# A change to a kernel

A Trainium2 kernel in Tile. Each change is traced through the code before it is run; then its result is given, and at the end why.

## The inputs

From the reference program:

~~~python
D_MODEL = 1024
BATCH = 1
SEQ = 256
DEPTH = 2
CTX_LEN = 256
GRID_W = 64
MLA_HEADS = 8
MLA_NOPE = 64
MLA_ROPE = 32
MLA_V = 64
MLA_QK = MLA_NOPE + MLA_ROPE
Q_LORA = 768
KV_LORA = 256
NA_HEADS = 8
NA_DIM = 64
NA_KH = 8
NA_KW = 16
D_FF = 4 * D_MODEL
N_BRANCH = 2
ROPE_BASE = 10000.0
ROPE_PAIRS = MLA_ROPE // 4
EPS = 1e-6
Q_BLOCK = 128
OFF_CQ = N_BRANCH * D_MODEL
OFF_CKV = OFF_CQ + Q_LORA
OFF_KR = OFF_CKV + KV_LORA
OFF_NA = OFF_KR + MLA_ROPE
IN_COLS = OFF_NA + 3 * NA_HEADS * NA_DIM
N_MEM = 256
GROUP_WIDTH = 512
D_MIX = 4 * GROUP_WIDTH
NORM_EPS = 1e-6
RET_HEADS = 4
RET_HEAD_DIM = 128
RET_CHUNK = 128
SSD_HEADS = 8
SSD_HEAD_DIM = 64
SSD_GROUPS = 2
SSD_STATE = 128
SSD_CONV = 4
SSD_CHUNK = 128
SSD_BC = SSD_GROUPS * SSD_STATE
SSD_CONV_DIM = GROUP_WIDTH + 2 * SSD_BC
SSD_NORM_GROUP = GROUP_WIDTH // SSD_GROUPS
DT_MIN = 1e-3
DT_MAX = 1e-1
A_INIT_MIN = 1.0
A_INIT_MAX = 16.0
SB_HEADS = 4
SB_HEAD_DIM = 128
SB_BLOCK = 128
MEM_HEADS = 4
MEM_HEAD_DIM = 128
def setup_inputs(seed=0):
    out = dict(first_inputs(seed))
    for name, value in second_inputs(seed + 1).items():
        if name != "x":
            out[name + "_2"] = value
    return out
def setup_inputs(seed=0):
    import zlib
    import numpy as np
    out = dict(_drawn_inputs(seed))
    spreads = {}
    factors = {'g_qa': 8.0,
     'g_mla_q': 8.0,
     'g_mla_k': 8.0,
     'g_na_q': 8.0,
     'g_na_k': 8.0,
     'rpb': 8.0,
     'pre_norm_g_2': 2.781,
     'post_norm_g_2': 4.782,
     'conv_b_2': 4.294,
     'd_skip_2': 200.0,
     'ssd_norm_g_2': 18.338,
     'mem_norm_g_2': 8.0}
    for name, (base, spread) in spreads.items():
        noise = np.random.default_rng([zlib.crc32(name.encode()), seed]).standard_normal(out[name].shape)
        drawn = base * np.exp(spread * noise) if base else spread * noise
        out[name] = jnp.asarray(drawn.astype(out[name].dtype))
    for name, factor in factors.items():
        out[name] = (out[name] * factor).astype(out[name].dtype)
    return out
~~~

## The kernel

This version passes the check below. Parts that the changes do not touch are left out, as marked.

~~~python
import numpy as np
import concourse.bass as bass
import concourse.tile as tile
from concourse import bacc as _bacc
from concourse import mybir
from concourse.bass_utils import run_bass_kernel_spmd
F32 = mybir.dt.float32
F32R = mybir.dt.float32r
I32 = mybir.dt.int32
AF = mybir.ActivationFunctionType
ALU = mybir.AluOpType
AX = mybir.AxisListType
PSUM = bass.MemoryType.PSUM
P = 128
EPS = 1e-6
WMAX = 1088
# ... lines 17 to 25 left out
PIECES = (2, 1, 1, 2, 1)
FIN = (3250, 3500, 1500, 700)
POST = (4000, 400)
# ... lines 29 to 34 stand in the diff
        self.n = 0
        self.fill = []
        self.bg = []
        self.credit = 0
        self.early = None
        self.pieces = 1
    def tl(self, pool, shape, dt, tag, bufs=None):
        self.n += 1
        kw = {} if bufs is None else {"bufs": bufs}
        return pool.tile(list(shape), dt, tag=tag, name=f"{tag}_{self.n}", **kw)
    def psum(self, tag, bufs):
        return self.tl(self.pp, [P, 512], F32, tag, bufs)
    def acc(self):
        return self.psum("acc", 3)
    def tp(self):
        return self.psum("tp", 3)
    def sc(self):
        return self.psum("s", 2)
    def mm(self, out, lhsT, rhs, start=True, stop=True):
        self.nc.tensor.matmul(out, lhsT, rhs, start=start, stop=stop)
    def mm3(self, out, a, b, start, stop):
# ... lines 56 to 61 stand in the diff
        self.nc.vector.scalar_tensor_tensor(out, a, s, b, op0, op1)
    def ts(self, out, a, s1, s2, op0, op1=None):
        if op1 is None:
# ... lines 65 to 67 left out
    def act(self, out, a, f, **kw):
        self.nc.scalar.activation(out, a, f, **kw)
    def copy(self, out, a):
        self.act(out, a, AF.Copy)
    def split(self, hi, lo, src):
        self.act(hi, src, AF.Copy)
        self.tt(lo, src, hi, ALU.subtract)
    def scaled(self, hi, lo, x, g):
        self.act(hi, x, AF.Identity, scale=g)
# ... lines 77 to 88 stand in the diff
        hi = self.tl(self.wp, [P, WMAX], F32R, "whi", 3)
        lo = self.tl(self.wp, [P, WMAX], F32R, "wlo", 3)
        m = self.pieces
        for c in range(m):
            c = slice(n * c // m, n * (c + 1) // m)
            self.split(hi[:, c], lo[:, c], raw[:, c])
        return hi, lo
    def hook(self, n=1):
        for _ in range(n):
            if self.fill:
                self.fill.pop(0)()
    def step(self, ns):
        self.credit += ns
        while self.credit > 0 and self.bg:
            d = next(self.bg[0], None)
            if d is None:
# ... lines 105 to 110 left out
    def run(self, gen):
        for _ in gen:
# ... lines 113 to 115 left out
    def weave(self, threads, depth, ns, pieces=1):
        self.pieces = pieces
        threads, active = list(threads), []
        while threads or active:
            if threads and len(active) < depth:
                active.append(threads.pop(0))
# ... lines 122 to 128 left out
    def gemm_a(self, *args, **kw):
        self.run(self.gen_a(*args, **kw))
    def gen_s(self, src, kts, xs, t, evac, fill=0, m=1, lock=False):
# ... lines 132 to 142 stand in the diff
                        evac(o, acc)
                    yield 1.25 * t
        self.hook(fill)
    def gen_a(self, srcs, kpc, cols, xs, tiles, evac, fill=0, lock=False, ready=None, alloc=None, late=0):
        ws = []
        for w in ready or [self.load_w(s, kpc * cols) for s in srcs]:
            ws.append([x[:, : kpc * cols].rearrange("p (k c) -> p k c", k=kpc) for x in w])
        last = len(srcs) * kpc - 1
        for i in range(0, len(tiles), 2):
            grp = tiles[i : i + 2]
            accs = [(alloc or self.acc)()[:, :cols] for _ in grp]
            order = [(c, t, acc, k) for c in range(len(ws)) for t, acc in zip(grp, accs) for k in range(kpc)]
# ... lines 155 to 159 left out
            for c, t, acc, k in order:
                w, kk = ws[c], c * kpc + k
                xa = (xs[kk][0][:, t[0] : t[0] + P], xs[kk][1][:, t[0] : t[0] + P])
                self.mm3(acc, xa, (w[0][:, k, :], w[1][:, k, :]), kk == 0, kk == last)
                if kk == last:
# ... lines 165 to 167 left out
    def rsqrt(self, src, shape, mul, add):
        nc, pool = self.nc, self.sp
        n = int(np.prod(shape[1:]))
        def t(dt=F32):
            x = self.tl(pool, [P, 32], dt, "rs", 10)[:, :n]
            return x.rearrange("p (a b) -> p a b", a=shape[1]) if len(shape) == 3 else x
        v, y, q, w = t(), t(), t(), t()
        self.ts(v, src, mul, add, ALU.mult, ALU.add)
# ... lines 176 to 180 left out
        self.stt(y, w, 1.875, y, ALU.add, ALU.mult)
        self.tt(q, y, y, ALU.mult)
        self.stt(q, q, -0.5, v, ALU.mult, ALU.mult)
        self.stt(y, q, 1.5, y, ALU.add, ALU.mult)
        return y
    def tok_sum(self, s, t):
        ps = self.tp()
        for i in range(t // P):
            self.mm(ps[:, i : i + 1], s[:, i * P : (i + 1) * P], self.ones[:, 0:1])
        return ps[:, : t // P]
    def spread(self, y, nt):
        dg = self.tl(self.sp, [P, 512], F32, "tmp", 3)[:, : nt * P]
        self.tt(
            dg.rearrange("p (a b) -> p a b", a=nt),
            self.ident.unsqueeze(1).to_broadcast([P, nt, P]),
            y.unsqueeze(2).to_broadcast([P, nt, P]),
# ... lines 197 to 199 left out
        self.mm(ps, self.ones, dg)
        return ps
    def squares(self, xs, t):
        s = None
        for i, x in enumerate(xs):
            q = self.tl(*((self.sp, [P, 512], F32, "sq", 2) if self.early is None else (self.early, [P, 512], F32, "sq0", 6)))
            q = q[:, :t]
            if i % 2 == 0 or i == len(xs) - 1:
# ... lines 208 to 210 left out
            if s is None:
# ... lines 212 to 215 left out
    def rms(self, xs, t, dim, lead=(0, 0), rest=1.0e9):
        s = self.squares(xs, t)
# ... lines 218 to 224 left out
    def gain(self, x, k, groups, new):
        v = new()
        for c0, c1, sa, _ in groups:
            self.act(v[:, c0:c1], x[:, c0:c1], AF.Identity, scale=sa[:, k : k + 1])
        return v
# ... lines 230 to 240 stand in the diff
                self.tt(u, v, r, ALU.mult)
            for c0, c1, _, sb in groups:
# ... lines 243 to 251 stand in the diff
        nc = self.nc
        st = self.tl(self.sp, [P, 4], F32, "st", 8)
        nc.vector.tensor_reduce(st[:, 0:1], s[:, :nk], axis=AX.X, op=ALU.max, negate=True)
        b = st[:, 0:1]
        if scale != 1.0:
            self.ts(st[:, 3:4], b, scale, None, ALU.mult)
            b = st[:, 3:4]
        p = self.tl(self.sp, [P, 512], F32, "p", 3)[:, :nk]
        self.act(p, s[:, :nk], AF.Exp, bias=b, scale=scale, accum_out=st[:, 1:2])
# ... lines 261 to 263 left out
    def turn(self, p, nk, dst):
# ... lines 265 to 267 left out
        self.copy(dst, tp.rearrange("p (a b) -> p a b", a=nk // P))
    def ada_chunk(self, l, m, kt):
# ... lines 270 to 274 left out
        for r in range(rs):
            y, g = self.ada_sum[:, r, :], self.sil[:, kt, r : r + 1]
            if kt == 0:
                self.act(y, raw, AF.Identity, scale=g)
            else:
                self.stt(y, raw, g, y, ALU.mult, ALU.add)
        if kt == 7:
            acc = self.acc()
            for r in range(rs):
                for g in range(4):
                    self.mm(
# ... lines 286 to 288 left out
            e = self.tl(self.sp, [P, 512], F32, "tmp", 3)[:, :256]
            self.copy(e, acc[:, :256])
# ... lines 291 to 293 left out
            bias = self.col1(l, 16 + 8 * m, 8).rearrange("p (g b) -> p b g", b=2)
# ... lines 295 to 306 left out
    def build(self):
        tc, nc, a = self.tc, self.nc, self.a
        with (
            tc.tile_pool(name="cp", bufs=1) as cp,
            tc.tile_pool(name="wp", bufs=3) as wp,
            tc.tile_pool(name="hp", bufs=16) as hp,
            tc.tile_pool(name="sp", bufs=2) as sp,
            tc.tile_pool(name="pp", bufs=2, space=PSUM) as pp,
            tc.tile_pool(name="dp", bufs=1, space=bass.MemoryType.DRAM) as dp,
        ):
# ... lines 317 to 341 left out
            with tc.tile_pool(name="s0", bufs=1) as s0:
# ... lines 343 to 347 left out
                xs = [x0[:, k, :] for k in range(8)]
                self.start(s0, xs)
            self.attention(0)
            with tc.tile_pool(name="xp", bufs=1) as xp:
# ... lines 352 to 355 left out
                with tc.tile_pool(name="mk", bufs=1) as mk:
# ... lines 357 to 361 left out
    def start(self, s0, xs):
        nc, a = self.nc, self.a
        mods = self.mods[0]
# ... lines 365 to 367 left out
        accs = [self.acc() for _ in range(3)] + [self.sc() for _ in range(2)]
        h = [self.pair(self.hp, "h", 512, 16) for _ in range(8)]
        fr, ra, raws, ws = {}, {}, {}, {}
# ... lines 371 to 418 left out
        def scale(k):
# ... lines 420 to 487 left out
        self.h, self.accs = h, accs
# ... lines 489 to 505 left out
    def memory(self, l, h, kv, keys, values, base=0):
# ... lines 507 to 519 left out
        for g in range(2 if values else 0):
            ws = [load(self.a["w_memv"][l, g, i]).rearrange("p (k c) -> p k c", k=4) for i in range(2)]
# ... lines 522 to 532 left out
    def groups1(self, l):
        mods = self.mods[l]
# ... lines 535 to 538 left out
    def attention(self, l):
        tc, nc, a = self.tc, self.nc, self.a
        last = l == 1
        tq = 256 if last else 512
        q0 = 512 - tq
        qts = [2, 3] if last else [0, 1, 2, 3]
        with tc.tile_pool(name=f"at{l}", bufs=2) as ap:
# ... lines 546 to 565 left out
            with tc.tile_pool(name=f"p1{l}", bufs=1) as p1:
                h = self.h
                hq = [(u[:, q0:], v[:, q0:]) for u, v in h]
                def lowrank(base, n, hx, t, gcol, accs=()):
# ... lines 570 to 586 left out
                    def finish():
# ... lines 588 to 593 left out
                        for k in range(n):
                            hi, lo = self.pair(ap, "A", t, self.na_bufs)
# ... lines 596 to 602 left out
                _, fkv = lowrank(6, 2, h, 512, 70, self.accs[:2])
# ... lines 604 to 610 left out
            with tc.tile_pool(name=f"ml{l}", bufs=1) as mp:
# ... lines 612 to 615 left out
                g = self.tl(self.sp, [P, 1], F32, "gqk", 2)
                self.stt(g, self.col1(l, 72, 1), 96**-0.5, self.col1(l, 73, 1), ALU.mult, ALU.mult)
                self.bg = [self.later(na_group, i) for i in (2, 3, 4, 5)]
                threads = []
                for hp in range(4):
                    def prep(hp=hp):
                        normed(hp)
                        out = []
                        for j in range(2):
                            c = slice((2 * hp + j) * 96, (2 * hp + j) * 96 + 96)
                            out.append(
# ... lines 627 to 632 left out
                    threads += self.attend(
                        y, hp, prep, [0, 0], 96, qts,
                        lambda t, j, hp=hp: v[:, t, (2 * hp + j) * 64 : (2 * hp + j) * 64 + 64],
# ... lines 636 to 638 left out
            with tc.tile_pool(name=f"th{l}", bufs=1) as thp:
                self.ada_pool = thp
                def gate(o, dst):
                    t = self.tl(thp, [P, tq], F32, "th", 16)
                    dst.append(t)
                    def ev(_, acc):
                        self.act(t, acc, AF.Tanh, scale=0.5)
                    return self.gen_s(a["w_s1"][l, o], range(8), hq, tq, ev, fill=1)
                th1, th2 = [], []
                for o in range(8):
# ... lines 649 to 654 stand in the diff
                        a["w_mla_o"][l, c], range(4), y, tq,
                        lambda o, acc, c=c: ev1(o, acc, c), m=2, fill=1,
                    )
                self.na_prep(l, na, qts)
                g = self.tl(self.sp, [P, 1], F32, "gqk", 2)
                self.tt(g, self.col1(l, 74, 1), self.col1(l, 75, 1), ALU.mult)
                yn = [None] * 4
                self.bg = [self.later(gate, 16 + o, th2) for o in range(8)]
                threads = []
                for hp in range(4):
                    def prep(hp=hp):
                        c = slice(hp * P, hp * P + P)
# ... lines 667 to 670 left out
                        bias = []
                        for j in range(2):
                            b = self.tl(ap, [P, 2, 256], F32, "bias", 2)
                            nc.sync.dma_start(b, a["rpb"][l, 2 * hp + j])
                            bias.append(b)
                        return [qk, qk], bias
                    threads += self.attend(
                        yn, hp, prep, [0, 64], 64, qts,
                        lambda t, j, hp=hp: na["v", t][:, hp * P + j * 64 : hp * P + j * 64 + 64],
                    )
                self.weave(threads, DEPTH[1], NA_NS[l], PIECES[1])
                self.flush()
# ... lines 683 to 693 stand in the diff
                        lambda o, acc, c=c: ev2(o, acc, c), m=2, fill=1, lock=c == 0,
                    )
                self.m = m
    def mla_proj(self, l, q, k, v, kr, cq, ckv, qts, q0):
        nc, a = self.nc, self.a
        sp = self.sp
        for g in range(3):
            self.gemm_a(
                [a["w_uq"][l, g, i] for i in range(2)], 3, 256, cq,
                [(t * P - q0, t) for t in qts],
                lambda t, acc, g=g: self.copy(q[:, t - qts[0], g * 256 : g * 256 + 256], acc),
            )
        def ev(t, acc, c):
            if c == 0:
                self.copy(
# ... lines 709 to 711 left out
            else:
                self.copy(v[:, t, :], acc)
# ... lines 714 to 760 left out
        kk = st[:, 1, :].rearrange("p (t h) -> p t h", t=4)
# ... lines 762 to 784 left out
    def na_prep(self, l, na, qts):
        nc, sp = self.nc, self.sp
# ... lines 787 to 800 left out
    def qk_t(self, d, qs, ks, g, qts):
        nc = self.nc
        out = []
        for which, src, tiles in (("q", qs, qts), ("k", ks, range(4))):
# ... lines 805 to 808 left out
            hi = self.tl(self.ap, [P, 512], F32R, "qk", 8)
            lo = self.tl(self.ap, [P, 512], F32R, "qk", 8)
# ... lines 811 to 817 left out
    def attend(self, dst, hp, prep, r0, d, qts, vsel):
        t = 256 if len(qts) == 2 else 512
        bias = r0[0] != r0[1]
# ... lines 821 to 849 left out
        def reduce(lat):
# ... lines 851 to 854 left out
            for kt in range(n):
                for j in range(2):
                    self.mm(
                        yp[64 * j : 64 * j + 64], vsel(kt, j), st[lat, j][:, kt, :], kt == 0, kt == n - 1
                    )
            c = slice(t - 256, t) if lat else slice(0, 256)
            hi, lo = dst[hp]
            self.split(hi[:, c], lo[:, c], yp)
        out = [start()]
        for lat in (True, False):
            tiles = [i for i in qts if (i >= 2) == lat]
            if tiles:
                both = [(0, 1)] if r0[0] != r0[1] else [(0,), (1,)]
                out += [item(lat, js, i, tok) for js in both for i, tok in enumerate(tiles)]
                out.append(reduce(lat))
        return out
    def ffn(self, l, t):
        tc, nc, a = self.tc, self.nc, self.a
        x, m, mods = self.x, self.m, self.mods[l]
        t0 = 512 - t
        groups = [(256 - t0, 512 - t0, 0)] + ([(0, 256, 1)] if t == 512 else [])
        xs = [x[:, k, t0:] for k in range(8)]
        gt = self.tl(self.sp, [P, 2, 8], F32, "ga", 2)
        rs = 2 - l
        self.ts(gt[:, :rs, :], mods[:, 2, :rs, :], 0.5, None, ALU.mult)
        with tc.tile_pool(name=f"ff{l}", bufs=1) as fp:
            self.ada_pool = fp
            mh = [self.tl(fp, [P, 256], F32, "memh", 8) for _ in range(8)]
            lazy = self.memory_h(mh, l)
            next(lazy)
            kv = self.tl(fp, [P, 2048 if l == 0 else 1024], F32, "kv")
            memory = self.memory(l, mh, kv, l == 0, l == 1)
            ga = self.tl(self.sp, [P, 2, 8], F32, "ga", 2)
            for r in range(rs):
                self.stt(ga[:, r, :], mods[:, 4, r, :], 1.0, self.col1(l, 8, 8), ALU.add, ALU.mult)
            gm = [(c0, c1, ga[:, r, :], mods[:, 3, r, :]) for c0, c1, r in groups]
            xg = []
            for o in range(8):
                if l == 0:
                    nc.sync.dma_start(x[:, o, 0:256], a["ctxT"][:, o, :])
                    nc.sync.dma_start(x[:, o, 256:512], a["xT"][:, o, :])
# ... lines 896 to 902 stand in the diff
            self.run(lazy)
            self.bg = [memory]
            ws = self.load2([a["w_ff1"][l, o] for o in range(2)])
            rb = self.rms(xs, t, 1024, LEAD[2 * l], MEM[2 * l])
# ... lines 907 to 915 stand in the diff
            nh = 2 if t == 512 else 1
            per = 32 // nh
            vs, g1 = [], None
            for hf in range(nh):
                if hf:
# ... lines 921 to 927 stand in the diff
                        ev(0, acc)
# ... lines 929 to 947 stand in the diff
            if l == 0:
                self.bg = [self.memory(l, mh, kv, False, True, 1024)]
                ws = self.first1(1)
                rb = self.rms(xs, t, 1024, LEAD[1], MEM[1])
                self.h, self.accs = self.norm_mod(vs, t, g1, rb, ws, LOCK[1])
                self.flush()
                nc.sync.dma_start(self.memd[:, 1024:2048], kv[:, 1024:2048])
    def hybrid(self, l, mkvs):
        tc, nc, a = self.tc, self.nc, self.a
        sp = self.sp
        xs = [self.x[:, k, 256:512] for k in range(8)]
        with tc.tile_pool(name=f"hy{l}", bufs=1) as yp:
            self.yp = yp
            nk = a["kc2"].shape[1] - 384
# ... lines 962 to 966 left out
            self.copy(cr[:, 0:384], tri[:, 0:384])
            self.copy(cr[:, 384:512], self.ones)
            self.strict, self.tri1, self.one_r = cr[:, 0:128], cr[:, 128:384], cr[:, 384:512]
            self.center, self.rcos, self.rsin = kc[:, 0:128], kc[:, 128:384], kc[:, 384:640]
# ... lines 971 to 983 left out
            def vgroup(i, dst, c0, **kw):
                return self.gen_a(
                    [a["w_v2"][l, i, j] for j in range(2)], 4, 256, hx, [(0, 0), (P, 1)],
                    lambda t, acc: self.act(
                        dst[:, t, c0 : c0 + 256], acc, AF.Identity, scale=tk[:, t : t + 1]
# ... lines 989 to 992 left out
            if l == 0:
                for _ in range(14):
                    next(head)
            s = self.squares(xs, 256)
            for _ in range(HEAD[0]):
                next(vg)
            ry = self.rsqrt(self.tok_sum(s, 256), [P, 2], 1.0 / 1024, EPS)
            for _ in range(14 - HEAD[0]):
# ... lines 1001 to 1003 left out
            self.run(vg)
            rx = self.spread(ry, 2)
# ... lines 1006 to 1016 stand in the diff
            def proj(o, ev):
                return self.gen_s(a["w_s2"][l, o], range(8), h, 256, lambda _, acc: ev(acc))
# ... lines 1019 to 1037 stand in the diff
                s = xc[o] = new()
# ... lines 1039 to 1047 stand in the diff
                        )
                    u = self.tl(self.yp, [P, 256], F32, "hg2", 2)
                    self.act(u, c, AF.Tanh, scale=0.5)
                    self.stt(s, u, 1.0, c, ALU.add, ALU.mult)
                return proj(o, ev)
            zg, rq, rk, rg, bq, bk, bg, mq, mg = ([] for _ in range(9))
# ... lines 1054 to 1061 left out
            delta, da = self.ssd_delta(l, dt)
            def spin(o, dst):
                t = new()
# ... lines 1065 to 1073 stand in the diff
            def bank(f, o, n, dst):
                return [self.later(f, o + i, dst) for i in range(n)]
            self.bg = bank(spin, 12, 4, rq) + bank(spin, 16, 4, rk) + bank(gate, 20, 4, rg)
            self.ssd(l, xc, delta, da, zg, out)
            self.flush()
            self.bg = bank(plain, 24, 4, bq) + bank(plain, 28, 4, bk) + bank(gate, 32, 4, bg)
            self.retention(rq, rk, rv, rg, out)
            self.flush()
            self.bg = bank(plain, 36, 4, mq) + bank(gate, 40, 4, mg)
            self.stick(bq, bk, sv, bg, out)
            self.flush()
            tot = []
            def half(o):
# ... lines 1087 to 1093 stand in the diff
                ps = []
                for t in range(2):
                    s = self.sc()
                    self.mm(s[:, 0:256], mq[hd][:, t * P : t * P + P], mkv[:, hd * 256 : hd * 256 + 256])
                    ps.append(self.softmax(s, 256, P**-0.5))
# ... lines 1099 to 1103 left out
                for j in range(2):
                    c = 1024 + j * 512 + hd * P
                    self.mm(o, mkv[:, c : c + P], dst[:, j, :], j == 0, j == 1)
                u = self.tl(self.yp, [P, 256], F32, "hg", 2)
                self.stt(u, o, 0.5, mg[hd], ALU.mult, ALU.mult)
# ... lines 1109 to 1111 left out
            else:
                end = Tail(self, ys)
# ... lines 1114 to 1120 left out
            if l == 0:
                mh = [self.f1() for _ in range(8)]
                lazy = self.memory_h(mh, 1)
                next(lazy)
# ... lines 1125 to 1131 stand in the diff
            if l == 0:
                self.run(lazy)
                self.bg = [self.memory(1, mh, mkvs[1], True, False)]
                w = self.load_dt(1)
            r = self.rms(tot, 256, 1024, LEAD[3], 1.0e9 if l else POST[0])
# ... lines 1137 to 1140 left out
            for o in range(8):
                self.stt(tot[o], tot[o], pg[:, o : o + 1], r, ALU.mult, ALU.mult)
                self.tt(xs[o], xs[o], tot[o], ALU.add)
                if l == 0:
                    hx.append(self.pre(1, o))
                    for _ in range(2 if o < 7 else 0):
# ... lines 1147 to 1153 left out
    def head(self, l, hx, ready=None):
        def ev(t, acc):
            y = self.tk[:, t : t + 1]
            self.act(self.rv[:, t, 0:256], acc[:, 0:256], AF.Identity, scale=y)
            self.act(self.dt[:, t, :], acc[:, 256:264], AF.Identity, scale=y)
        srcs = [self.a["w_dt"][l, i] for i in range(2)]
        return self.gen_a(srcs, 4, 264, hx, [(0, 0), (P, 1)], ev, lock=True, ready=ready)
    def pre(self, l, k):
        hi, lo = self.pair(self.hp, "h", 256, 16)
        self.scaled(hi, lo, self.x[:, k, 256:512], self.col2(l, k, 1))
        return hi, lo
    def f1(self):
        return self.tl(self.yp, [P, 256], F32, "f", 25)
    def ssd_delta(self, l, dt):
        sp = self.sp
# ... lines 1169 to 1172 left out
        self.tt(v, dt, pr[:, 0:8].unsqueeze(1).to_broadcast([P, 2, 8]), ALU.add)
        self.act(e, v, AF.Abs)
        self.act(e, e, AF.Exp, scale=-1.0)
# ... lines 1176 to 1193 left out
    def ssd(self, l, xc, half, da, zg, out):
        nc, yp, sp = self.nc, self.yp, self.sp
# ... lines 1196 to 1207 left out
        for g in range(2):
            cb = self.sc()
# ... lines 1210 to 1219 left out
        def pair(p):
            ws = []
            for j in range(2):
                hd = 2 * p + j
                st = self.tl(yp, [P, 4, 128], F32R, "seg", 2)
                for i in range(2):
                    d0, d1 = dr[i][:, 0, hd : hd + 1], dr[i][:, 1, hd : hd + 1]
                    self.ts(st[:, i, :], self.strict.bitcast(F32), d0, None, ALU.mult)
                    self.ts(st[:, 2 + i, :], self.strict.bitcast(F32), d1, None, ALU.mult)
                s = self.sc()
                for i in range(2):
                    self.mm(s[:, 0:256], st[:, i, :], self.tri1, i == 0, False)
                for i in range(2):
                    self.mm(s[:, 128:256], dh[:, i, 1, hd : hd + 1].to_broadcast([P, P]), self.tri1[:, 0:128], False, i == 1)
                for i in range(2):
                    self.mm(s[:, 256:384], st[:, 2 + i, :], self.tri1[:, 0:128], i == 0, i == 1)
                w = self.tl(yp, [P, 384], F32, "w384", 6)
                self.act(w, s[:, 0:384], AF.Exp)
                nc.gpsimd.tensor_tensor(w, w, cbs[hd // 4], ALU.mult)
                ws.append(w)
            yield
            y = self.tp()[:, 0:256]
            for j in range(2):
                hd = 2 * p + j
                c = slice(hd * 64, hd * 64 + 64)
                self.mm(y[64 * j : 64 * j + 64], xdt[0][:, c], ws[j][:, 0:256], True, False)
                self.mm(y[64 * j : 64 * j + 64, 128:256], xdt[1][:, c], ws[j][:, 256:384], False, True)
            u = self.f1()
            d = self.col2(l, 68, 4)
            half_d = self.tl(sp, [P, 1], F32, "dh", 2)
            self.ts(half_d, d[:, p : p + 1], 0.5, None, ALU.mult)
            self.stt(u, xc[p], half_d, y, ALU.mult, ALU.add)
            self.tt(u, u, zg[p], ALU.mult)
            us.append(u)
# ... lines 1254 to 1309 left out
    def stick(self, bq, bk, sv, bg, out):
        nc, yp, sp = self.nc, self.yp, self.sp
# ... lines 1312 to 1321 left out
        self.act(e, e, AF.Exp, scale=-1.0)
        self.act(e, e, AF.Ln, bias=1.0)
# ... lines 1324 to 1353 left out
class Tail:
    def __init__(self, body, ys):
        self.b, self.ys = body, ys
        self.gain, *self.prod = [body.tl(body.yp, [P, 4, 384], F32, "stk", 3) for _ in range(3)]
        self.gain, *self.prod = [
            x.rearrange("p a b -> p (a b)")[:, 0:1024] for x in (self.gain, *self.prod)
        ]
        body.nc.sync.dma_start(self.gain, body.a["pg_row"])
        self.ss = body.tl(body.yp, [P, 2, 2], F32, "ss")
    def x(self, t, fh):
        return self.b.x[:, 4 * fh : 4 * fh + 4, t * P : t * P + P]
    def tot(self, t, fh):
        return self.b.x[:, 4 * fh : 4 * fh + 4, 256 + t * P : 256 + t * P + P]
    def turn(self):
        for t in range(2):
            for fh in range(2):
                tp = self.b.tp()
                src = self.tot(t, fh)
# ... lines 1372 to 1383 left out
    def second(self, t, fh, acc):
        b, tot = self.b, self.tot(t, fh)
# ... lines 1386 to 1389 left out
        b.act(p4(q), tot, AF.Square, accum_out=self.ss[:, t, fh : fh + 1])
# ... lines 1391 to 1399 left out
def _s(w, kts=8, cols=P):
# ... lines 1401 to 1409 left out
def _layout(i):
# ... lines 1411 to 1431 left out
    hp = np.concatenate([np.arange(64), 64 + rp])
# ... lines 1433 to 1451 left out
        b.reshape(L, 8, 2, P, 256).transpose(0, 1, 3, 2, 4).astype(np.float32, copy=False)
# ... lines 1453 to 1476 left out
    one = np.ones(P, np.float32)
# ... lines 1478 to 1532 left out
~~~

## The check

Each version is built for the chip and then run in the instruction-level simulator with its race detector on. The run must end, and the outputs must be finite and agree with the reference within bounds. A version can fail by a data race, a semaphore race, a deadlock, NaN or inf, wrong values, a read of memory that it has not written, or a refusal by the build. The simulator fills memory that was never written with NaN and refuses most reads of bytes that still belong to an earlier tile. Tile gives a tile its slot at its first write; tiles of one tag take their slots in the order in which the code first writes them, while other ready work may be reordered; a deadlock over slots is found when the kernel is built.

## Change 1, to the kernel above

~~~diff
--- before.py
+++ after.py
@@ -29,6 +29,14 @@
 HEAD = (4,)
 MLA_NS = (240, 290)
 NA_NS = (560, 440)
+class Pair(tuple):
+    def __new__(cls, hi, lo, both=None):
+        self = super().__new__(cls, (hi, lo))
+        self.both = both
+        return self
+class Halves:
+    def __init__(self, bank):
+        self.bank, self.a, self.b = bank, bank[:, 0:256], bank[:, 256:512]
 class Body:
     def __init__(self, tc, a):
         self.tc, self.nc, self.a = tc, tc.nc, a
@@ -56,6 +64,25 @@
         self.mm(out, a[0], b[1], start, False)
         self.mm(out, a[1], b[0], False, False)
         self.mm(out, a[0], b[0], False, stop)
+    def mm_wide(self, acc, a, b, start, stop):
+        if start:
+            self.mm(acc.bank, a[0], b.both, True, False)
+        self.mm(acc.a, a[1], b[0], False, False)
+        if not start:
+            self.mm(acc.bank, a[0], b.both, False, stop)
+    def bank(self, x, t):
+        acc = self.acc()
+        return acc[:, :t] if getattr(x, "both", None) is None else Halves(acc)
+    def dot(self, acc, a, b, start, stop):
+        (self.mm_wide if isinstance(acc, Halves) else self.mm3)(acc, a, b, start, stop)
+    def join(self, acc, out):
+        if not isinstance(acc, Halves):
+            return acc
+        self.copy(out, acc.b)
+        self.tt(out, acc.a, out, ALU.add)
+        return out
+    def parts(self, acc, c=slice(None)):
+        return [acc.a[:, c], acc.b[:, c]] if isinstance(acc, Halves) else [acc[:, c]]
     def tt(self, out, a, b, op):
         self.nc.vector.tensor_tensor(out, a, b, op)
     def stt(self, out, a, s, b, op0, op1):
@@ -77,12 +104,12 @@
         self.stt(lo, x, g, hi, ALU.mult, ALU.subtract)
     def pair(self, pool, tag, t, bufs=None, parts=P):
         if t == 512:
-            return (
+            return Pair(
                 self.tl(pool, [P, 512], F32R, tag, bufs)[:parts],
                 self.tl(pool, [P, 512], F32R, tag, bufs)[:parts],
             )
         x = self.tl(pool, [P, 512], F32R, tag, bufs)
-        return x[:parts, 0:t], x[:parts, t : 2 * t]
+        return Pair(x[:parts, 0:t], x[:parts, t : 2 * t], x[:parts, 0 : 2 * t])
     def load_w(self, src, n):
         raw = self.tl(self.wp, [P, WMAX], F32, "raw", 3)
         self.nc.sync.dma_start(raw[:, :n], src)
@@ -132,11 +159,11 @@
         w = self.load_w(src, len(kts) * P * m)
         w = [x[:, : len(kts) * P * m].rearrange("p (k c) -> p k c", k=len(kts)) for x in w]
         for os in [range(m)] if lock else [(o,) for o in range(m)]:
-            accs = [self.acc()[:, :t] for _ in os]
+            accs = [self.bank(xs[kts[0]], t) for _ in os]
             for i, k in enumerate(kts):
                 for o, acc in zip(os, accs):
                     c = slice(o * P, (o + 1) * P)
-                    self.mm3(
+                    self.dot(
                         acc, (w[0][:, i, c], w[1][:, i, c]), xs[k], i == 0, i == len(kts) - 1
                     )
                     if i == len(kts) - 1:
@@ -230,11 +257,12 @@
     def load2(self, srcs):
         return [self.load_w(x, 1024) for x in srcs]
     def norm_mod(self, vs, t, groups, r, ws, ns):
-        accs = [self.acc()[:, :t] for _ in ws]
+        accs = [self.acc() for _ in ws]
+        accs = [Halves(acc) if t == 256 else acc[:, :t] for acc in accs]
         ws = [[x[:, :1024].rearrange("p (k c) -> p k c", k=8) for x in w] for w in ws]
         out = []
         for k, v in enumerate(vs):
-            hi, lo = self.pair(self.hp, "h", t, 16)
+            hi, lo = x = self.pair(self.hp, "h", t, 16)
             u = v
             if r is not None:
                 u = self.tl(self.sp, [P, 512], F32, "tmp", 3)[:, :t]
@@ -243,9 +271,9 @@
                 c, b = slice(c0, c1), sb[:, k : k + 1]
                 self.act(hi[:, c], u[:, c], AF.Identity, bias=b)
                 self.stt(lo[:, c], u[:, c], b, hi[:, c], ALU.add, ALU.subtract)
-            out.append((hi, lo))
+            out.append(x)
             for w, acc in zip(ws, accs):
-                self.mm3(acc, (w[0][:, k, :], w[1][:, k, :]), out[k], k == 0, k == 7)
+                self.dot(acc, (w[0][:, k, :], w[1][:, k, :]), out[k], k == 0, k == 7)
             self.step(ns)
         return out, accs
     def softmax(self, s, nk, scale):
@@ -649,6 +677,7 @@
                     self.run(gate(8 + o, th1))
                 def ev1(o, acc, c=0):
                     t = th1[c * 2 + o]
+                    acc = self.join(acc, self.tl(self.sp, [P, 512], F32, "tmp", 3)[:, :tq])
                     self.stt(t, t, 1.0, acc, ALU.add, ALU.mult)
                 for c in range(4):
                     self.gemm_s(
@@ -683,11 +712,12 @@
                 m = []
                 def ev2(o, acc, c=0):
                     i = c * 2 + o
+                    acc = self.join(acc, self.tl(self.sp, [P, 512], F32, "tmp", 3)[:, :tq])
                     self.stt(th2[i], th2[i], 1.0, acc, ALU.add, ALU.mult)
                     self.tt(th2[i], th2[i], th1[i], ALU.add)
-                    hi, lo = self.pair(self.hp, "h", tq, 16)
-                    self.split(hi, lo, th2[i])
-                    m.append((hi, lo))
+                    x = self.pair(self.hp, "h", tq, 16)
+                    self.split(*x, th2[i])
+                    m.append(x)
                 for c in range(4):
                     self.gemm_s(
                         a["w_na_o"][l, c], range(4), yn, tq,
@@ -896,7 +926,8 @@
                 def ev(_, acc, o=o):
                     for c0, c1, r in groups:
                         c = slice(c0, c1)
-                        self.stt(xs[o][:, c], acc[:, c], gt[:, r, o : o + 1], xs[o][:, c], ALU.mult, ALU.add)
+                        for part in self.parts(acc, c):
+                            self.stt(xs[o][:, c], part, gt[:, r, o : o + 1], xs[o][:, c], ALU.mult, ALU.add)
                     xg.append(self.gain(xs[o], o, gm, lambda: self.tl(fp, [P, 512], F32, "hid", 32)[:, :t]))
                 self.gemm_s(a["w_out"][l, o], range(8), m, t, ev)
                 next(lazy, None)
@@ -907,9 +938,9 @@
             hid = []
             def square(u):
                 nc.gpsimd.tensor_tensor(u, u, u, ALU.mult)
-                hi, lo = self.pair(fp, "hid", t, 32)
-                self.split(hi, lo, u)
-                hid.append((hi, lo))
+                x = self.pair(fp, "hid", t, 32)
+                self.split(*x, u)
+                hid.append(x)
             h, accs = self.norm_mod(xg, t, gm, rb, ws, LOCK[2 * l])
             self.flush()
             nc.sync.dma_start(self.memd[:, 2048 * l : 2048 * l + 1024], kv[:, 0:1024])
@@ -921,7 +952,7 @@
                     hid = []
                 def ev(_, acc):
                     u = self.tl(self.sp, [P, 512], F32, "tmp", 3)[:, :t]
-                    self.act(u, acc, AF.Relu)
+                    self.act(u, self.join(acc, u), AF.Relu)
                     square(u)
                 if hf == 0:
                     for acc in accs:
@@ -929,19 +960,20 @@
                 for o in range(0 if hf else 2, per):
                     self.gemm_s(a["w_ff1"][l, hf * per + o], range(8), h, t, ev, fill=1)
                 for o in range(8):
-                    acc = self.acc()[:, :t]
+                    acc = self.bank(hid[0], t)
                     for kg in range(per // 8):
                         w = self.load_w(a["w_ff2"][l, o, hf * (per // 8) + kg], 1024)
                         w = [z[:, :1024].rearrange("p (k c) -> p k c", k=8) for z in w]
                         for k in range(8):
                             kk = kg * 8 + k
-                            self.mm3(acc, (w[0][:, k, :], w[1][:, k, :]), hid[kk], kk == 0, kk == per - 1)
+                            self.dot(acc, (w[0][:, k, :], w[1][:, k, :]), hid[kk], kk == 0, kk == per - 1)
                         self.hook(1)
                     for c0, c1, r in groups:
                         c = slice(c0, c1)
-                        self.stt(
-                            xs[o][:, c], acc[:, c], mods[:, 5, r, o : o + 1], xs[o][:, c], ALU.mult, ALU.add
-                        )
+                        for part in self.parts(acc, c):
+                            self.stt(
+                                xs[o][:, c], part, mods[:, 5, r, o : o + 1], xs[o][:, c], ALU.mult, ALU.add
+                            )
                     if l == 0 and hf:
                         g1 = g1 or self.groups1(1)
                         vs.append(self.gain(xs[o], o, g1, lambda: self.tl(self.hp, [P, 512], F32, "h", 16)))
@@ -1006,11 +1038,11 @@
             self.run(vgroup(1, sv, 0))
             h = []
             for k in range(8):
-                hi, lo = self.pair(self.hp, "h", 256, 16)
+                x = self.pair(self.hp, "h", 256, 16)
                 u = self.tl(sp, [P, 512], F32, "tmp", 3)[:, :256]
                 self.stt(u, xs[k], pg[:, k : k + 1], rx, ALU.mult, ALU.mult)
-                self.split(hi, lo, u)
-                h.append((hi, lo))
+                self.split(*x, u)
+                h.append(x)
             ys = [None] * 16
             def new():
                 return self.f1()
@@ -1019,19 +1051,19 @@
             def plain(o, dst):
                 t = new()
                 dst.append(t)
-                return proj(o, lambda acc: self.act(t, acc, AF.Copy))
+                return proj(o, lambda acc: self.join(acc, t))
             def gate(o, dst):
                 t = new()
                 dst.append(t)
                 def ev(acc):
                     u = self.tl(self.yp, [P, 256], F32, "hg", 2)
-                    self.act(u, acc, AF.Tanh, scale=0.5)
-                    self.stt(t, u, 1.0, acc, ALU.add, ALU.mult)
+                    self.join(acc, t)
+                    self.act(u, t, AF.Tanh, scale=0.5)
+                    self.stt(t, u, 1.0, t, ALU.add, ALU.mult)
                 return proj(o, ev)
             def out(i, src):
-                hi, lo = self.pair(self.hp, "h", 256, 16)
-                self.split(hi, lo, src)
-                ys[i] = (hi, lo)
+                ys[i] = self.pair(self.hp, "h", 256, 16)
+                self.split(*ys[i], src)
             cw, cb = self.col2(l, 24, 32), self.col2(l, 56, 8)
             xc = [None] * 8
             def conv(o):
@@ -1039,9 +1071,9 @@
                 def ev(acc):
                     b = self.tl(yp, [P, 260], F32, "pad", 2)
                     nc.gpsimd.memset(b[:, 0:3], 0.0)
-                    self.act(b[:, 3:259], acc, AF.Copy)
+                    self.join(acc, b[:, 3:259])
                     c = self.tl(self.yp, [P, 256], F32, "hg", 2)
-                    self.act(c, acc, AF.Identity, bias=cb[:, o : o + 1], scale=cw[:, 24 + o : 25 + o])
+                    self.act(c, b[:, 3:259], AF.Identity, bias=cb[:, o : o + 1], scale=cw[:, 24 + o : 25 + o])
                     for kk in range(3):
                         self.stt(
                             c, b[:, kk : kk + 256], cw[:, kk * 8 + o : kk * 8 + o + 1], c, ALU.mult, ALU.add
@@ -1065,9 +1097,10 @@
                 dst.append(t)
                 def ev(acc):
                     sw = self.tl(self.yp, [P, 256], F32, "hg", 2)
-                    self.act(sw[0:64], acc[64:128], AF.Copy)
-                    self.act(sw[64:128], acc[0:64], AF.Copy)
-                    self.tt(t, acc, self.rcos, ALU.mult)
+                    self.join(acc, t)
+                    self.act(sw[0:64], t[64:128], AF.Copy)
+                    self.act(sw[64:128], t[0:64], AF.Copy)
+                    self.tt(t, t, self.rcos, ALU.mult)
                     nc.gpsimd.tensor_tensor(sw, sw, self.rsin, ALU.mult)
                     nc.gpsimd.tensor_tensor(t, t, sw, ALU.add)
                 return proj(o, ev)
@@ -1087,7 +1120,7 @@
                 t = new()
                 tot.append(t)
                 return self.gen_s(
-                    a["w_out2"][l, 0, o], range(8), ys, 256, lambda _, acc: self.act(t, acc, AF.Copy)
+                    a["w_out2"][l, 0, o], range(8), ys, 256, lambda _, acc: self.join(acc, t)
                 )
             def recall(hd):
                 dst = self.tl(yp, [P, 512], F32, "b2k", 3).rearrange("p (a b) -> p a b", a=2)
@@ -1125,7 +1158,8 @@
                 nc.sync.dma_start(mkvs[1][:, 1024:2048], self.memd[:, 2048:3072])
             for o in range(8):
                 def ev(_, acc, o=o):
-                    self.tt(tot[o], acc, tot[o], ALU.add)
+                    for part in self.parts(acc):
+                        self.tt(tot[o], part, tot[o], ALU.add)
                 self.gemm_s(a["w_out2"][l, 1, o], range(8), ys[8:], 256, ev)
                 if l == 0:
                     next(lazy, None)
~~~

### Trace

**Step 1, the diff in order.**
- New `Pair` (a tuple of two with `.both`) and `Halves` (a bank with views `a` = 0:256, `b` = 256:512).
- New `mm_wide`, `bank`, `dot`, `join`, `parts`.
- `pair` returns `Pair`. `both` is None at t=512; otherwise it is `x[:parts, 0:2t]` of the one tile holding hi and lo.
- `gen_s`: accumulators come from `self.bank`, products from `self.dot`; PSUM tag "acc".
- `norm_mod`: `Halves` at t=256, and `Pair` objects kept.
- `ev1`, `ev2`: `join` into a "tmp" tile.
- `ffn`: `parts` in the w_out and ff2 evacuations, `join` before Relu, `Pair` in `square`.
- `hybrid`: `Pair` in `h` and `ys`; `join` in plain, gate, conv, spin and half; `parts` in the second w_out2 pass.

**Step 2, arithmetic of `mm_wide`.** At k=0, `mm(acc.bank, a[0], b.both, True, False)` puts whi·xhi in columns 0:256 and whi·xlo in 256:512. Then `mm(acc.a, a[1], b[0], False, False)` adds wlo·xhi to 0:256. At k=3, the small product comes first, then the wide one with start False. At k=7, the wide one carries `stop`. Each half gets its terms for all eight k, and a+b equals the three products of `mm3`. A call with start and stop both true would lose its stop, but the shortest chain is `range(4)`.

**Step 3, written bits.** Could the narrow matmul meet a clear bit and overwrite? The first wide matmul has start and covers all 512 columns of a 2 KiB bank. The Trainium skill's PSUM page says a first matmul clears the bank's bits and sets those of what it writes, and that later ones add where set. All 512 columns are set before `acc.a` is touched. Nothing else opens a group in that bank, since `acc()` is a full [P, 512] tile. The output is 512 fp32, exactly one bank.

**Step 4, are hi and lo adjacent and fully written?** At t=256, hi is x[:, 0:256] and lo is x[:, 256:512], so both = 0:512. Writers: `norm_mod` in layer 1 has groups `[(256 - 256, 512 - 256, 0)]`, so c = 0:256 for hi and lo. `split(*x, u)` writes both whole in `square`, `h` and `ys`. In `reduce`, layer 1 has t=256 and qts [2, 3], so `c = slice(t - 256, t)` = 0:256 on both halves over 128 partitions. No NaN column reaches the wide read. All are F32R, and a 512-column F32R moving operand already occurs in layer 0.

**Step 5, does the kind of accumulator match the evacuator?** `hq` is rebuilt as plain tuples, so `getattr(x, "both", None)` is None and `gate` in attention gets a plain AP, which its Tanh can read. Layer 1's `self.h` and `self.accs` come from `norm_mod` at t=512, so `both` is None and accs are plain for `lowrank(..., self.accs[:2])`. For y and yn, the creation inside `attend` is left out; `ev1` and `ev2` pass through `join`, which accepts either kind. For m at layer 1, `ev` uses `parts`. For hid and norm_mod's accs, Relu goes through `join`. In the hybrid, the four printed users of `proj` all call `join`. Lines 1054 to 1061 are left out; the names filled there (zg, xc) match gate and conv. `gen_a` takes `xs[kk][0]` and `[1]` and calls `mm3`, untouched by the subclass. Memory's inputs `mh` are F32 tiles, not pairs.

**Step 6, mixed lists.** `bank` looks only at `xs[kts[0]]`. Could `ys[0]` still be None while later ones are pairs? The first `mm3` used `xs[k]` at the same resumption of the generator, before any yield, so the entry already had to exist. In `ys[8:]` every entry is made by `out`, at 256. In `ff2`, per = 32 at layer 1 and all 32 entries of hid come from `square` at one t.

**Step 7, `join`.** `copy(out, acc.b)` on ScalarE, then `tensor_tensor(out, acc.a, out, add)` on VectorE: one PSUM input, one SBUF input, fp32 out. The skill forbids two PSUM tensor inputs to VectorE; here there is one. Both touch one bank from two engines, but the second reads `out`, which the first writes, so they are ordered. The next user of the bank waits on the tile's release.

**Step 8, `parts` accumulation.** `stt(xs, part, g, xs, mult, add)` twice gives xs + g·a + g·b, which is xs + g·acc. Columns: c = 0:256 applied inside each half, within bounds. At layer 0 the list has one element, as before. For tot, a and b are added in turn, the second reading the first's result under tracking.

**Step 9, in-place evacuations.**
- Gate: t = acc, u = tanh(t/2), t = (u+1)·t. Correct.
- Conv: b[:, 3:259] holds the sum; columns 0:3 are memset. The final tap reads b[:, 3:259], then the shifted taps read b[:, kk:kk+256] up to column 258. All written.
- Spin: `sw[0:64]` from `t[64:128]` and the reverse happen before `self.tt(t, t, self.rcos)` overwrites t; the write-after-read is tracked. The copies have one SBUF input and start at partitions 0 and 64, as before. The `tt` has both SBUF inputs starting at partition 0.

**Step 10, slots.** "tmp" has 3 buffers. `ev1` at layer 1 writes one, reads it in the next instruction and drops it. `ev2` does the same before its "h" pair, with no cycle. In layer 0 the argument `self.tl(self.sp, ..., "tmp", 3)` is evaluated though `join` returns acc at once, so that tile is never written. A slot is taken at the first write, so none is held; whether the builder objects to an untouched tile, the Trainium skill does not say. In gate, t ("f") is now first written before u ("hg"); both are free of mutual waiting, since each older "hg" tile's readers precede in code. PSUM counts stay 3+3+2 = 8 banks.

**Step 11, names and Python.** `self.bank` is a method, while hybrid's local `bank(f, o, n, dst)` is called unqualified. `hi, lo = x = self.pair(...)` binds both. `self.split(*ys[i], src)` expands to three arguments. A tuple subclass accepts the attribute `both`.

**Step 12, weighing.** No fault follows from the printed lines. The riskiest new access is the 512-column accumulation mixed with the narrow one in the same bank. It is closed by `if start: self.mm(acc.bank, a[0], b.both, True, False)`, which comes first and covers everything. What remains is the never-written "tmp" tile and an unprinted consumer of `proj`. The forecast is a pass.

Verdict before the run: it passes the check (chance of passing: 87 in 100).

### Result

The version passed the check. It also gave the right result on a Trainium2 chip.

## Why change 1 passed

A near version was refused by the build:

~~~text
AssertionError: Matmult output 0 (acc_1872_9724): the access pattern [[512, 128], [0, 2], [1, 256]] ([step, count] pairs, steps in elements) names some elements more than once. No semaphore wait can go between two writes of one instruction, and bass does not define which of them stays (an accumulating DMA loses additions). Name each element once, or split the instruction into several, each waiting for the one before to complete.
  line 124, in run: for _ in gen:
  line 151, in gen_s: self.mm3(
  line 69, in mm3: self.mm(out.unsqueeze(1).to_broadcast([out.shape[0], 2, t]), a[0], both, False, stop)
  line 59, in mm: self.nc.tensor.matmul(out, lhsT, rhs, start=start, stop=stop)
~~~

From that version to this one (the hunks that bear on the fault; 16 others are left out):

~~~diff
--- before.py
+++ after.py
@@ -35,4 +35,7 @@
         self.both = both
         return self
+class Halves:
+    def __init__(self, bank):
+        self.bank, self.a, self.b = bank, bank[:, 0:256], bank[:, 256:512]
 class Body:
     def __init__(self, tc, a):
@@ -59,13 +62,26 @@
         self.nc.tensor.matmul(out, lhsT, rhs, start=start, stop=stop)
     def mm3(self, out, a, b, start, stop):
-        both = getattr(b, "both", None)
-        if both is None:
-            self.mm(out, a[0], b[1], start, False)
-            self.mm(out, a[1], b[0], False, False)
-            self.mm(out, a[0], b[0], False, stop)
-        else:
-            t = both.shape[2]
-            self.mm(out, a[1], b[0], start, False)
-            self.mm(out.unsqueeze(1).to_broadcast([out.shape[0], 2, t]), a[0], both, False, stop)
+        self.mm(out, a[0], b[1], start, False)
+        self.mm(out, a[1], b[0], False, False)
+        self.mm(out, a[0], b[0], False, stop)
+    def mm_wide(self, acc, a, b, start, stop):
+        if start:
+            self.mm(acc.bank, a[0], b.both, True, False)
+        self.mm(acc.a, a[1], b[0], False, False)
+        if not start:
+            self.mm(acc.bank, a[0], b.both, False, stop)
+    def bank(self, x, t):
+        acc = self.acc()
+        return acc[:, :t] if getattr(x, "both", None) is None else Halves(acc)
+    def dot(self, acc, a, b, start, stop):
+        (self.mm_wide if isinstance(acc, Halves) else self.mm3)(acc, a, b, start, stop)
+    def join(self, acc, out):
+        if not isinstance(acc, Halves):
+            return acc
+        self.copy(out, acc.b)
+        self.tt(out, acc.a, out, ALU.add)
+        return out
+    def parts(self, acc, c=slice(None)):
+        return [acc.a[:, c], acc.b[:, c]] if isinstance(acc, Halves) else [acc[:, c]]
     def tt(self, out, a, b, op):
         self.nc.vector.tensor_tensor(out, a, b, op)
@@ -94,6 +110,5 @@
             )
         x = self.tl(pool, [P, 512], F32R, tag, bufs)
-        both = x[:parts, : 2 * t].rearrange("p (a b) -> p a b", a=2)
-        return Pair(x[:parts, 0:t], x[:parts, t : 2 * t], both)
+        return Pair(x[:parts, 0:t], x[:parts, t : 2 * t], x[:parts, 0 : 2 * t])
     def load_w(self, src, n):
         raw = self.tl(self.wp, [P, WMAX], F32, "raw", 3)
@@ -145,9 +160,9 @@
         w = [x[:, : len(kts) * P * m].rearrange("p (k c) -> p k c", k=len(kts)) for x in w]
         for os in [range(m)] if lock else [(o,) for o in range(m)]:
-            accs = [self.acc()[:, :t] for _ in os]
+            accs = [self.bank(xs[kts[0]], t) for _ in os]
             for i, k in enumerate(kts):
                 for o, acc in zip(os, accs):
                     c = slice(o * P, (o + 1) * P)
-                    self.mm3(
+                    self.dot(
                         acc, (w[0][:, i, c], w[1][:, i, c]), xs[k], i == 0, i == len(kts) - 1
                     )
~~~

The easiest place to break was putting whi·xhi and whi·xlo into one accumulator with a single matmul. The near version did this with `out.unsqueeze(1).to_broadcast([out.shape[0], 2, t])`. The build refused its output pattern `[[512, 128], [0, 2], [1, 256]]`, because the step of 0 with count 2 names each of the 256 columns twice inside one instruction. The message gives the rule: no semaphore wait can go between two writes of one instruction.

`mm_wide` sends the same moving columns, now plain `x[:parts, 0 : 2 * t]`, to `acc.bank`. That is 512 distinct fp32 columns, exactly one PSUM bank. Halves 0:256 and 256:512 are added only later, by `self.copy(out, acc.b)` and `self.tt(out, acc.a, out, ALU.add)`, or by two `stt`/`tt` steps over `self.parts`. `join` thus gives VectorE one PSUM input; the Trainium skill's PSUM page says a second would be read as zeros.

The narrow `self.mm(acc.a, a[1], b[0], False, False)` has no start of its own. It is safe because `if start: self.mm(acc.bank, a[0], b.both, True, False)` precedes it. By the same page, that start clears the bits of the bank and sets those of all 512 columns, so later products add. Each half then holds its own terms, and a + b equals what `mm3` summed.

The trace in hindsight. The forecast was right. Steps 2 and 3 decided it: wide product first, whole bank covered, each output column named once per instruction; step 7 closed the evacuation. The trace never asked about repeated output elements, the near version's fault, but the bank layout it followed excludes them.

Step 9 is false in "up to column 258": the last shifted tap is kk = 2, `b[:, 2:258]`, whose highest column is 257. The conclusion that all are written stands.

Step 5 rested on left-out lines for the makers of y and yn and for the callers that fill zg and xc. The pass settles that these work. It also settles step 10's doubt: the layer 0 "tmp" tile that `join` ignores and nobody writes is accepted by the build.

To carry over. When several matmuls are fused into a wider one, check that the output access pattern names each PSUM element once, that the first start matmul covers every column later accumulated without start (or that the first matmul on the columns it leaves out finds all its bits clear and overwrites), and that each evacuator adds the separate halves with at most one PSUM tensor input per VectorE instruction.
